# A change to a kernel

A Trainium2 kernel in Tile. Each change is traced through the code before it is run; then its result is given, and at the end why.

## The inputs

From the reference program:

~~~python
D_MODEL = 1024
BATCH = 1
SEQ = 256
DEPTH = 2
DEC_BATCH = 8
DEC_SEQ = 4
PAST_LEN = 256
PAGE_SIZE = 128
N_EVEN = (DEPTH + 1) // 2
N_ODD = DEPTH // 2
HEAD_DIM = 64
N_ATTN_HEADS = (D_MODEL // 2) // HEAD_DIM
ATTN_WIDTH = N_ATTN_HEADS * HEAD_DIM
POOL_WIDTH = D_MODEL // 2
POOL_WINDOWS = (2, 4, 8, 16)
N_POOL_GROUPS = len(POOL_WINDOWS)
POOL_GROUP = POOL_WIDTH // N_POOL_GROUPS
POOL_HIST = max(POOL_WINDOWS) - 1
MOBA_BLOCK = 256
MOBA_TOPK = 3
PROMPT_Q_BLOCK = 16
SAMPLE_Q_BLOCK = 1
ROPE_THETA = 10000.0
SGU_WIDTH = D_MODEL
SGU_CHUNK = 128
N_SGU_GROUPS = 8
SGU_GROUP = SGU_WIDTH // N_SGU_GROUPS
D_FF = 4 * D_MODEL
NORM_EPS = 1e-6
LN_EPS = 1e-5
kernel_name = 'moba_pool_gmlp_hybrid_step'
_first_inputs = setup_inputs
_narrow_inputs = setup_inputs
~~~

The reference program's inputs, by name, type and shape:

~~~text
x_prompt: float32 [1, 256, 1024]
x_sample: float32 [8, 4, 1024]
cache_k: float32 [1, 20, 128, 8, 64]
cache_v: float32 [1, 20, 128, 8, 64]
state_pool: float32 [1, 8, 15, 512]
page_table: int32 [8, 2]
norm_mix: float32 [2, 1024]
w_in_even: float32 [1, 1024, 2048]
w_o_even: float32 [1, 1024, 1024]
w_pool: float32 [1, 4, 128, 128]
pool_scale: float32 [1, 512]
w_in_odd: float32 [1, 1024, 2048]
sgu_ln_g: float32 [1, 1024]
sgu_ln_b: float32 [1, 1024]
sgu_w: float32 [1, 8, 128, 128]
sgu_b: float32 [1, 8, 128]
w_o_odd: float32 [1, 1024, 1024]
norm_ffn: float32 [2, 1024]
w_ffn_up: float32 [2, 1024, 4096]
w_ffn_down: float32 [2, 4096, 1024]
norm_final: float32 [1024]
~~~

## The kernel

This version passes the check below.

~~~python
from contextlib import ExitStack
import numpy as np
import concourse.bass as bass
import concourse.tile as tile
from concourse import mybir
from concourse._compat import with_exitstack
F32 = mybir.dt.float32
F32R = mybir.dt.float32r
I32 = mybir.dt.int32
AF = mybir.ActivationFunctionType
ALU = mybir.AluOpType
AX = mybir.AxisListType
P = 128
D = 1024
KC = D // P
TP = 256
NSEQ = 8
DS = 4
TS = NSEQ * DS
T = TP + TS
HIST = 15
SEG = HIST + DS
PB = HIST + TP
FTW = PB + NSEQ * SEG
NPG = 2
NEG = -3.0e38
RMS_EPS = 1e-6
LN_EPS = 1e-5
BLK = 256
NBLK = 88
NPAGE = 3
WB = 4
WR = 3
IDLE = 9
C_ID, C_MASK, C_SMASK, C_INV = 0, 128, 512, 576
C_W = 640
@with_exitstack
def decoder_step(ctx, tc, w, xt, vecs, rope, consts, kt, vc, pt, state, wpool, sgw, sgws, sgb, lng, lnb,
                 oy, ok, ov, opool, osgu):
    nc = tc.nc
    ve, se, ge, pe = nc.vector, nc.scalar, nc.gpsimd, nc.tensor
    cp = ctx.enter_context(tc.tile_pool(name="cp", bufs=1))
    wp = ctx.enter_context(tc.tile_pool(name="wp", bufs=1))
    xp = ctx.enter_context(tc.tile_pool(name="xp", bufs=1))
    tp = ctx.enter_context(tc.tile_pool(name="tp", bufs=1))
    pp = ctx.enter_context(tc.tile_pool(name="pp", bufs=4, space=bass.MemoryType.PSUM))
    def bank(name, tag="fill"):
        return pp.tile([P, 512], F32, tag=tag, name=name)
    raw, wh, wl = {}, {}, {}
    state_w = {"dma": 0}
    def w_load(upto):
        for b in range(state_w["dma"], min(upto, NBLK)):
            raw[b] = wp.tile([P, 8, BLK], F32, tag="raw", name=f"raw{b}", bufs=WR)
            wh[b], wl[b] = {}, {}
            nc.sync.dma_start(raw[b], w[b].rearrange("p (k c) -> p k c", k=8))
            state_w["dma"] = b + 1
    def w_part(b, k0, k1):
        if b >= NBLK:
            return
        half, o = k0 // 4, 4 * (k0 // 4)
        if half not in wh[b]:
            wh[b][half] = wp.tile([P, 4, BLK], F32R, tag="wh", name=f"wh{b}_{half}", bufs=WB)
            wl[b][half] = wp.tile([P, 4, BLK], F32R, tag="wl", name=f"wl{b}_{half}", bufs=WB)
        src = raw[b][:, k0:k1, :]
        hi, lo = wh[b][half][:, k0 - o:k1 - o, :], wl[b][half][:, k0 - o:k1 - o, :]
        se.activation(hi, src, AF.Copy)
        ve.tensor_sub(lo, src, hi.bitcast(F32))
    def mm(ps, b, m, kc, parts, first, last):
        xhi, xlo = parts
        cols = slice(m * P, (m + 1) * P)
        hi, lo = wh[b][kc // 4][:, kc % 4, cols], wl[b][kc // 4][:, kc % 4, cols]
        pe.matmul(ps, hi, xhi, start=first, stop=False)
        pe.matmul(ps, hi, xlo, start=False, stop=False)
        pe.matmul(ps, lo, xhi, start=False, stop=last)
    def run(b, ps, xs, first=True, last=True, order=range(8), fills={}, apart=False):
        w_load(b + WR)
        if b > 0:
            w_part(b + 1, 4, 8)
        order = list(order)
        if apart:
            steps = [(kc, m) for m in range(2) for kc in order]
        else:
            steps = [(kc, m) for kc in order for m in range(2)]
        for i, (kc, m) in enumerate(steps):
            if i == 8:
                w_part(b + 2, 0, 4)
            if i % 2 == 0:
                for f in fills.get(i // 2, ()):
                    f()
            mm(ps[m], b, m, kc, xs(kc), first and kc == order[0], last and kc == order[-1])
    def block(b, xs, tag="main", **kw):
        ps = [bank(f"ps{b}_{m}", tag)[:, :T] for m in range(2)]
        run(b, ps, xs, **kw)
        return ps
    x = xp.tile([P, KC, T], F32, name="x")
    xh = xp.tile([P, KC, T], F32R, name="xh")
    xl = xp.tile([P, KC, T], F32R, name="xl")
    gv = cp.tile([P, 60], F32, name="gv")
    cst = cp.tile([P, C_W], F32, name="cst")
    ones = cp.tile([P, P], F32, name="ones")
    ident = cst[:, C_ID:C_ID + P]
    G_MIX0, G_MIX1, G_FFN0, G_FFN1, G_FIN, G_LNG, G_LNB, G_PS = 0, 8, 16, 24, 32, 40, 48, 56
    def xs(kc):
        return xh[:, kc, :], xl[:, kc, :]
    norm = {}
    def split_x(kc, g):
        gs = gv[:, g + kc:g + kc + 1]
        se.activation(xh[:, kc, :], x[:, kc, :], AF.Copy, scale=gs)
        ve.scalar_tensor_tensor(xl[:, kc, :], x[:, kc, :], gs, xh[:, kc, :].bitcast(F32),
                                op0=ALU.mult, op1=ALU.subtract)
    def square(kc):
        half = kc // 4
        sq = tp.tile([P, T], F32, tag=f"sq{half}{int(kc % 4 > 0)}", name="sq")
        if half == 0:
            ge.tensor_mul(sq, x[:, kc, :], x[:, kc, :])
        else:
            se.activation(sq, x[:, kc, :], AF.Square)
        if kc % 4 == 0:
            norm[half] = sq
        elif half == 0:
            ge.tensor_add(norm[0], norm[0], sq)
        else:
            ve.tensor_add(norm[1], norm[1], sq)
    def rsqrt(y, v, shape, tag):
        t = tp.tile(shape, F32, tag=tag, name="nt")
        yi = y.bitcast(I32)
        ve.tensor_scalar(yi, v.bitcast(I32), 1, None, op0=ALU.logical_shift_right)
        ve.tensor_scalar(yi, yi, -1.0, float(0x5F3759DF), op0=ALU.mult, op1=ALU.add)
        for _ in range(3):
            ve.scalar_tensor_tensor(t, y, -0.5, y, op0=ALU.mult, op1=ALU.mult)
            ve.tensor_mul(t, t, v)
            ve.scalar_tensor_tensor(y, t, 1.5, y, op0=ALU.add, op1=ALU.mult)
    def finish_norm(r):
        ps = bank("ss")[:, :T]
        pe.matmul(ps, ones, norm[0], start=True, stop=False)
        pe.matmul(ps, ones, norm[1], start=False, stop=True)
        v = tp.tile([P, T], F32, tag="sq01", name="nv")
        ve.tensor_scalar(v, ps, 1.0 / D, RMS_EPS, op0=ALU.mult, op1=ALU.add)
        rsqrt(r, v, [P, T], "sq11")
    def residual(n, ps, g):
        ve.tensor_add(x[:, n, :], ps, x[:, n, :])
        split_x(n, g)
        square(n)
    def ffn(layer, b0, gnext):
        hh = hp.tile([P, 32, T], F32R, name=f"hh{layer}")
        hl = hp.tile([P, 32, T], F32R, name=f"hl{layer}")
        rr = hp.tile([P, T], F32, name="rr")
        def scale():
            finish_norm(rr)
            ge.tensor_mul(rr, rr, rr)
        for b in range(16):
            ps = block(b0 + b, xs, fills={4: [scale]} if b == 1 else {})
            for m in range(2):
                n = 2 * b + m
                act = hp.tile([P, T], F32, tag="act", name="act", bufs=2)
                se.activation(act, ps[m], AF.Relu)
                h = hp.tile([P, T], F32, tag="h", name="h", bufs=2)
                ve.scalar_tensor_tensor(h, ps[m], 0.0, act, op0=ALU.max, op1=ALU.mult)
                se.activation(hh[:, n, :], h, AF.Copy)
                ve.tensor_sub(hl[:, n, :], h, hh[:, n, :].bitcast(F32))
        for mp in range(4):
            ps = [bank(f"pd{layer}_{mp}_{m}", "main")[:, :T] for m in range(2)]
            for kb in range(4):
                run(b0 + 16 + mp * 4 + kb, ps, lambda kc: (hh[:, kb * 8 + kc, :], hl[:, kb * 8 + kc, :]),
                    first=kb == 0, last=kb == 3, apart=kb == 3)
            for m in range(2):
                n = 2 * mp + m
                d = hp.tile([P, T], F32, tag="d", name="d", bufs=2)
                ve.tensor_mul(d, ps[m], rr)
                if gnext is not None:
                    residual(n, d, gnext)
                else:
                    ve.tensor_add(x[:, n, :], d, x[:, n, :])
                    square(n)
    ve.memset(ones, 1.0)
    tick = tp.tile([P, 1], F32, name="tick")
    se.activation(tick, ones[:, 0:1], AF.Copy)
    idle = bank("idle")[:, :P]
    for _ in range(IDLE):
        pe.matmul(idle, ones, ones, start=True, stop=True)
    nc.sync.dma_start(gv, vecs)
    raw[0] = wp.tile([P, 8, BLK], F32, tag="raw", name="raw0", bufs=WR)
    wh[0], wl[0] = {}, {}
    state_w["dma"] = 1
    w0 = w[0].rearrange("p (k c) -> p k c", k=8)
    for k0, k1 in ((0, 1), (1, 2), (2, 4), (4, 6), (6, 8)):
        nc.sync.dma_start(x[:, k0:k1, :], xt[k0:k1].rearrange("k p t -> p k t"))
        nc.sync.dma_start(raw[0][:, k0:k1, :], w0[:, k0:k1, :])
        for kc in range(k0, k1):
            split_x(kc, G_MIX0)
            w_part(0, kc, kc + 1)
    w_load(2)
    w_part(1, 0, 4)
    w_part(1, 4, 8)
    for kc in range(KC):
        square(kc)
    with ExitStack() as actx:
        ap = actx.enter_context(tc.tile_pool(name="ap", bufs=1))
        a2 = actx.enter_context(tc.tile_pool(name="a2", bufs=2))
        rp = ap.tile([P, 2, T], F32, name="rp")
        nc.sync.dma_start(rp, rope)
        ptb = ap.tile([P, NSEQ * NPG], I32, name="ptb")
        nc.gpsimd.dma_start(ptb, bass.AP(tensor=pt.tensor, offset=pt.offset, ap=[[0, P], [1, NSEQ * NPG]]))
        row = ap.tile([P, 1], F32, name="row")
        ge.iota(row, pattern=[[0, 1]], base=0, channel_multiplier=1, allow_small_or_imprecise_dtypes=True)
        idx = ap.tile([P, NSEQ * NPG], I32, name="idx")
        ve.tensor_scalar(idx, ptb, float(P), row, op0=ALU.mult, op1=ALU.add)
        qT = ap.tile([P, 4, T], F32, tag="qT", name="qT")
        kT = ap.tile([P, 4, T], F32, tag="kT", name="kT")
        vT = ap.tile([P, 4, T], F32, tag="vT", name="vT")
        ft = ap.tile([P, 4, FTW], F32, name="ft")
        qbd = ap.tile([P, 4, NSEQ, 2 * DS], F32, name="qbd")
        qb = ap.tile([P, 4, NSEQ, 64], F32R, name="qb")
        pb = ap.tile([P, NPG, NSEQ, 64], F32R, name="pb")
        wpl = ap.tile([P, 4, P], F32, name="wpl")
        ge.memset(qbd, 0.0)
        ge.memset(ft[:, :, 0:HIST], 0.0)
        nc.gpsimd.dma_start(ft[:, :, PB:], state)
        nc.gpsimd.dma_start(wpl, wpool)
        for c in range(4):
            ge.tensor_copy(qb[:, c], qbd[:, 0:1].rearrange("p c s e -> p c (s e)").to_broadcast([P, 8, 64]))
        pages = {}
        def fetch(kind, src, s):
            t = ap.tile([P, NPG, 512], F32, tag="page", name=f"{kind}{s}", bufs=NPAGE)
            for pg in range(NPG):
                i = s * NPG + pg
                nc.gpsimd.indirect_dma_start(
                    out=t[:, pg, :], out_offset=None, in_=src,
                    in_offset=bass.IndirectOffsetOnAxis(ap=idx[:, i:i + 1], axis=0))
            pages[kind, s] = [t]
        def part(kind, s):
            t = pages[kind, s][0]
            hi = ap.tile([P, NPG, 512], F32R, tag="pgh", name=f"{kind}h{s}", bufs=2)
            lo = ap.tile([P, NPG, 512], F32R, tag="pgl", name=f"{kind}l{s}", bufs=2)
            se.activation(hi, t, AF.Copy)
            ve.tensor_sub(lo, t, hi.bitcast(F32))
            pages[kind, s] = [hi, lo]
        def rotate(ps, dst):
            sw = a2.tile([P, T], F32, tag="sw", name="sw")
            for q in range(4):
                se.activation(sw[32 * q:32 * q + 32], ps[32 * (q ^ 1):32 * (q ^ 1) + 32], AF.Copy)
            ve.tensor_mul(dst, ps, rp[:, 0, :])
            ge.tensor_mul(sw, sw, rp[:, 1, :])
            ve.tensor_add(dst, dst, sw)
        def qk(c, psq, psk):
            rotate(psq, qT[:, c, :])
            rotate(psk, kT[:, c, :])
            for j in range(2):
                r = slice(64 * j, 64 * j + 64)
                ge.tensor_copy(qbd[r, c, :, j * DS:(j + 1) * DS], qT[r, c, TP:T].rearrange("p (s q) -> p s q", q=DS))
            hi = qb[:, c, :, c * 8:(c + 1) * 8]
            se.activation(hi, qbd[:, c], AF.Copy)
            ve.tensor_sub(qb[:, c, :, 32 + c * 8:40 + c * 8], qbd[:, c], hi.bitcast(F32))
        PR, PT = {}, {}
        def scores(h):
            c, j = divmod(h, 2)
            r = slice(64 * j, 64 * j + 64)
            ps = bank(f"S{h}")[:, :384]
            pe.matmul(ps[:, 0:128], qT[r, c, 0:128], kT[r, c, 0:128], start=True, stop=True)
            pe.matmul(ps[:, 128:384], qT[r, c, 128:256], kT[r, c, 0:256], start=True, stop=True)
            s = a2.tile([P, 384], F32, tag="S", name="S", bufs=4)
            ve.scalar_tensor_tensor(s, ps, 0.125, cst[:, C_MASK:C_MASK + 384], op0=ALU.mult, op1=ALU.add)
            st = a2.tile([P, 6], F32, tag="st", name="st", bufs=4)
            for i, cols in enumerate((slice(0, 128), slice(128, 384))):
                ve.tensor_reduce(st[:, i:i + 1], s[:, cols], axis=AX.X, op=ALU.max, negate=True)
                se.activation(s[:, cols], s[:, cols], AF.Exp, bias=st[:, i:i + 1], accum_out=st[:, 2 + i:3 + i])
            ve.reciprocal(st[:, 4:6], st[:, 2:4])
            for i, cols in enumerate((slice(0, 128), slice(128, 384))):
                ve.tensor_scalar(s[:, cols], s[:, cols], st[:, 4 + i:5 + i], None, op0=ALU.mult)
            PR[h] = s
        def turn(h):
            ps = bank(f"PT{h}")[:, :384]
            for i in range(3):
                pe.transpose(ps[:, i * P:(i + 1) * P], PR[h][:, i * P:(i + 1) * P], ident)
            PT[h] = ap.tile([P, 384], F32, name=f"PT{h}")
            se.activation(PT[h], ps, AF.Copy)
        sN = ap.tile([TS, NSEQ, 32], F32, name="sN")
        sS = {}
        for g in range(2):
            sS[g] = ap.tile([P, T], F32, name=f"sS{g}")
        def sample_scores_new():
            ps = bank("spn")[:, :256].rearrange("p (c s e) -> p c s e", c=4, s=NSEQ)
            for c in range(4):
                pe.matmul(ps[:TS, c], kT[:, c, TP:T], qbd[:, c].rearrange("p s e -> p (s e)"), start=True, stop=True)
            for c in range(4):
                ve.tensor_copy(sN[:, :, c * 8:(c + 1) * 8], ps[:TS, c])
        def sample_scores(s):
            ps = bank(f"sps{s}")[:64, :256]
            hi, lo = pages["K", s]
            out = ps.rearrange("p (g k) -> p g k", g=NPG)
            for c in range(4):
                cols = slice(c * P, (c + 1) * P)
                if c == 3:
                    pe.matmul(out[0:32], qb[:, c, s, 0:32], lo[:, :, cols], start=False, stop=False)
                pe.matmul(out, qb[:, c, s, :], hi[:, :, cols], start=c == 0, stop=c == 3)
                if c < 3:
                    pe.matmul(out[0:32], qb[:, c, s, 0:32], lo[:, :, cols], start=False, stop=False)
            r = slice(32 * (s % 4), 32 * (s % 4) + 32)
            low = a2.tile([32, 512], F32, tag="low", name="low")[:, :256]
            se.activation(low, ps[32:64], AF.Copy, scale=0.125)
            ve.scalar_tensor_tensor(sS[s // 4][r, 0:256], ps[0:32], 0.125, low, op0=ALU.mult, op1=ALU.add)
        def sample_softmax(g):
            ps = bank(f"sn{g}")[:, :TS]
            pe.transpose(ps, sN[:, 4 * g:4 * g + 4, :].rearrange("p s e -> p (s e)"), ident[:TS, :TS])
            s = sS[g]
            o = C_SMASK + g * TS
            ve.scalar_tensor_tensor(s[:, TP:T], ps, 0.125, cst[:, o:o + TS], op0=ALU.mult, op1=ALU.add)
            st = a2.tile([P, 6], F32, tag="st", name="st", bufs=4)
            ve.tensor_reduce(st[:, 0:1], s, axis=AX.X, op=ALU.max, negate=True)
            se.activation(s, s, AF.Exp, bias=st[:, 0:1], accum_out=st[:, 1:2])
            ve.reciprocal(st[:, 2:3], st[:, 1:2])
            ve.tensor_scalar(s, s, st[:, 2:3], None, op0=ALU.mult)
        pN = ap.tile([TS, 2, P], F32, name="pN")
        def sample_turn(g):
            ps, p = bank(f"sp{g}"), sS[g]
            for pg in range(NPG):
                pe.transpose(ps[:, pg * P:(pg + 1) * P], p[:, pg * P:(pg + 1) * P], ident)
            pe.transpose(ps[:TS, 256:384], p[:, TP:T], ident)
            src = ps[:, :256].rearrange("p (a s e) -> p a s e", a=NPG, s=4)
            for pg in range(NPG):
                hi = pb[:, pg, 4 * g:4 * g + 4, 0:32]
                se.activation(hi, src[:, pg], AF.Copy)
                ve.tensor_sub(pb[:, pg, 4 * g:4 * g + 4, 32:64], src[:, pg], hi.bitcast(F32))
            ve.tensor_copy(pN[:, g, :], ps[:TS, 256:384])
        pol, po = {}, {}
        def pool_window(g, ps):
            wnd = 2 << g
            body = ft[:, g, HIST:PB]
            seg = ft[:, g, PB:].rearrange("p (s w) -> p s w", w=SEG)
            ve.tensor_mul(body, ps[:, 0:TP], r0[:, 0:TP])
            ve.tensor_mul(seg[:, :, HIST:], ps[:, TP:T].rearrange("p (s q) -> p s q", q=DS),
                          r0[:, TP:T].rearrange("p (s q) -> p s q", q=DS))
            cur = ft[:, g, :]
            for lv in range(g + 1):
                d = 1 << lv
                nxt = a2.tile([P, FTW], F32, tag="win", name="win")
                lo = 2 * d - 1
                ge.tensor_add(nxt[:, lo:], cur[:, lo:], cur[:, lo - d:FTW - d])
                cur = nxt
            po[g] = a2.tile([P, 384], F32, tag="S", name=f"po{g}", bufs=4)[:, :T]
            cseg = cur[:, PB:].rearrange("p (s w) -> p s w", w=SEG)
            ve.scalar_tensor_tensor(po[g][:, 16:TP], cur[:, HIST + 16:PB], 1.0 / wnd, body[:, 16:],
                                    op0=ALU.mult, op1=ALU.subtract)
            ve.scalar_tensor_tensor(po[g][:, TP:T].rearrange("p (s q) -> p s q", q=DS), cseg[:, :, HIST:], 1.0 / wnd,
                                    seg[:, :, HIST:], op0=ALU.mult, op1=ALU.subtract)
            early = a2.tile([P, 16], F32, tag="early", name="early")
            ge.tensor_mul(early, cur[:, HIST:HIST + 16], cst[:, C_INV + 16 * g:C_INV + 16 * g + 16])
            ge.tensor_sub(po[g][:, 0:16], early, body[:, 0:16])
        def pool_map(g):
            ps = bank(f"pw{g}")[:, :T]
            pe.matmul(ps, wpl[:, g, :], po[g], start=True, stop=True)
            sc = gv[:, G_PS + g:G_PS + g + 1]
            if not pol:
                pol["h"] = ap.tile([P, 4, T], F32R, tag="vT", name="ph")
                pol["l"] = ap.tile([P, 4, T], F32R, name="pl")
            hi = pol["h"][:, g, :]
            se.activation(hi, ps, AF.Copy, scale=sc)
            ve.scalar_tensor_tensor(pol["l"][:, g, :], ps, sc, hi.bitcast(F32), op0=ALU.mult, op1=ALU.subtract)
        vtok = {}
        def value_turn(i):
            n = (P, P, TS)[i]
            ps = bank(f"vt{i}")
            for c in range(4):
                pe.transpose(ps[:n, c * P:(c + 1) * P], vT[:, c, i * P:i * P + n], ident)
            vtok[i] = ap.tile([n, 512], F32, name=f"vtok{i}")
            se.activation(vtok[i], ps[:n], AF.Copy)
        att = {}
        def prompt_values(c):
            if c == 0:
                att["h"] = ap.tile([P, 4, T], F32R, tag="qT", name="ah")
                att["l"] = ap.tile([P, 4, T], F32R, tag="kT", name="al")
            ps = bank(f"O{c}")[:, :TP]
            for j in range(2):
                h = 2 * c + j
                r = slice(64 * j, 64 * j + 64)
                pe.matmul(ps[r, 0:TP], vtok[0][:, h * 64:(h + 1) * 64], PT[h][:, 0:256], start=True, stop=False)
                pe.matmul(ps[r, 128:TP], vtok[1][:, h * 64:(h + 1) * 64], PT[h][:, 256:384], start=False, stop=True)
            hi = att["h"][:, c, 0:TP]
            se.activation(hi, ps, AF.Copy)
            ve.tensor_sub(att["l"][:, c, 0:TP], ps, hi.bitcast(F32))
        new = ap.tile([P, 4, NSEQ, 2 * DS], F32, name="new")
        asm = ap.tile([P, 4, NSEQ, DS], F32, name="asm")
        rows = {}
        for g in range(2):
            rows[g] = ap.tile([P, 512], F32, name=f"rows{g}")
        def sample_values_new():
            ps = bank("pn")[:, :256].rearrange("p (c s e) -> p c s e", c=4, s=NSEQ)
            for c in range(4):
                pe.matmul(ps[:, c], vtok[2][:, c * P:(c + 1) * P],
                          pN.rearrange("p g (s e) -> p (g s) e", e=32)[:, :, c * 8:(c + 1) * 8], start=True, stop=True)
            se.activation(new, ps, AF.Copy)
        def sample_values(s):
            ps = bank(f"so{s}")[:64]
            hi, lo = pages["V", s]
            pe.matmul(ps, pb[:, 0, s, :], hi[:, 0, :], start=True, stop=False)
            for pg in range(NPG):
                pe.matmul(ps[0:32], pb[:, pg, s, 0:32], lo[:, pg, :], start=False, stop=False)
            pe.matmul(ps, pb[:, 1, s, :], hi[:, 1, :], start=False, stop=True)
            r = slice(32 * (s % 4), 32 * (s % 4) + 32)
            low = a2.tile([32, 512], F32, tag="low", name="lowv")
            se.activation(low, ps[32:64], AF.Copy)
            ve.tensor_add(rows[s // 4][r], ps[0:32], low)
        def sample_out(g):
            for c in range(4):
                ps = bank(f"st{g}{c}")[:, :P]
                pe.transpose(ps, rows[g][:, c * P:(c + 1) * P], ident)
                pv = ps.rearrange("p (s e) -> p s e", s=4)
                for j in range(2):
                    r = slice(64 * j, 64 * j + 64)
                    e = slice(j * DS, (j + 1) * DS)
                    ve.tensor_add(asm[r, c, 4 * g:4 * g + 4], pv[r, :, c * 8 + j * DS:c * 8 + (j + 1) * DS],
                                  new[r, c, 4 * g:4 * g + 4, e])
        def sample_split():
            asf = asm.rearrange("p c s q -> p c (s q)")
            hi = att["h"][:, :, TP:T]
            se.activation(hi, asf, AF.Copy)
            ve.tensor_sub(att["l"][:, :, TP:T], asf, hi.bitcast(F32))
        do = lambda f, *a: (lambda: f(*a))
        r0 = tp.tile([P, T], F32, tag="rstd", name="r0")
        def scale0():
            finish_norm(r0)
            ve.tensor_mul(rp[:, 0, :], rp[:, 0, :], r0)
            ve.tensor_mul(rp[:, 1, :], rp[:, 1, :], r0)
        pq = block(0, xs)
        pk = block(1, xs, fills={1: [scale0]})
        nc.sync.dma_start(cst, consts)
        for c in range(2):
            qk(c, pq[c], pk[c])
        fetch("K", kt, 0)
        pq = block(2, xs, tag="fill")
        fetch("K", kt, 1)
        pk = block(3, xs, fills={5: [do(scores, 0)], 7: [do(scores, 1)]})
        for c in range(2):
            qk(2 + c, pq[c], pk[c])
        nc.gpsimd.dma_start(ok, kT)
        fetch("K", kt, 2)
        part("K", 0)
        pv = block(4, xs, fills={1: [do(scores, 2)], 2: [do(turn, 0)], 3: [do(scores, 3)], 4: [do(turn, 1)],
                                 6: [do(turn, 2), sample_scores_new], 7: [do(scores, 4)]})
        for m in range(2):
            ve.tensor_mul(vT[:, m, :], pv[m], r0)
        part("K", 1)
        def samples(s):
            sample_scores(s)
            if s + 3 < NSEQ:
                fetch("K", kt, s + 3)
            else:
                fetch("V", vc, s - 5)
            if s + 2 < NSEQ:
                part("K", s + 2)
            else:
                part("V", s - 6)
        pv = block(5, xs, fills={0: [do(turn, 3)], 1: [do(samples, 0)], 2: [do(scores, 5)], 3: [do(turn, 4)],
                                 4: [do(samples, 1)], 5: [do(scores, 6)], 6: [do(turn, 5)], 7: [do(samples, 2)]})
        for m in range(2):
            ve.tensor_mul(vT[:, 2 + m, :], pv[m], r0)
        nc.gpsimd.dma_start(ov, vT)
        pc = block(6, xs, fills={0: [do(samples, 3)], 1: [do(scores, 7)], 2: [do(turn, 6)], 3: [do(samples, 4)],
                                 4: [do(value_turn, 0)], 5: [do(samples, 5), do(value_turn, 1)],
                                 6: [do(turn, 7), do(sample_softmax, 0)], 7: [do(samples, 6)]})
        pool_window(2, pc[0])
        pool_window(3, pc[1])
        def values(s):
            sample_values(s)
            if s + 3 < NSEQ:
                fetch("V", vc, s + 3)
            if s + 2 < NSEQ:
                part("V", s + 2)
        pc = block(7, xs, apart=True,
                   fills={0: [do(value_turn, 2)], 1: [do(samples, 7)], 2: [do(prompt_values, 0)],
                          3: [do(sample_softmax, 1)], 4: [do(sample_turn, 0)], 5: [do(prompt_values, 1)],
                          6: [do(values, 0)], 7: [do(sample_turn, 1)]})
        pool_window(0, pc[0])
        pool_window(1, pc[1])
        nc.gpsimd.dma_start(opool, ft[:, :, TP:])
        values(1)
        pool_map(2)
        prompt_values(2)
        values(2)
        prompt_values(3)
        sample_values_new()
        values(3)
        pool_map(3)
        values(4)
        sample_out(0)
        values(5)
        pool_map(0)
        values(6)
        pool_map(1)
        values(7)
        sample_out(1)
        sample_split()
        def oin(kc):
            src = att if kc < 4 else pol
            return src["h"][:, kc % 4, :], src["l"][:, kc % 4, :]
        for b in range(4):
            ps = block(8 + b, oin, order=(4, 5, 6, 7, 0, 1, 2, 3), apart=b == 3)
            for m in range(2):
                residual(2 * b + m, ps[m], G_FFN0)
    with ExitStack() as hctx:
        hp = hctx.enter_context(tc.tile_pool(name="hp0", bufs=1))
        ffn(0, 12, G_MIX1)
    with ExitStack() as actx:
        ap = actx.enter_context(tc.tile_pool(name="gp", bufs=1))
        wt = ap.tile([P, 8, P], F32, name="wt")
        wts = ap.tile([TS, 8, TS], F32, name="wts")
        bs = ap.tile([P, 8, P], F32, name="bs")
        lgb = ap.tile([TS, 2, D], F32, name="lgb")
        nc.gpsimd.dma_start(wt, sgw)
        nc.gpsimd.dma_start(wts, sgws)
        nc.gpsimd.dma_start(bs, bass.AP(tensor=sgb.tensor, offset=sgb.offset, ap=[[0, P], [1, 8 * P]]))
        nc.gpsimd.dma_start(lgb[:, 0], bass.AP(tensor=lng.tensor, offset=lng.offset, ap=[[0, TS], [1, D]]))
        nc.gpsimd.dma_start(lgb[:, 1], bass.AP(tensor=lnb.tensor, offset=lnb.offset, ap=[[0, TS], [1, D]]))
        ge.affine_select(out=wt, in_=wt, pattern=[[0, 8], [1, P]], compare_op=ALU.is_ge, fill=0.0, base=0,
                         channel_multiplier=-1)
        ge.affine_select(out=wts, in_=wts, pattern=[[0, 8], [1, TS]], compare_op=ALU.is_ge, fill=0.0, base=0,
                         channel_multiplier=-1)
        def row_sums():
            for i in range(2):
                ps = bank(f"rw{i}")
                pe.matmul(ps, ones, wt[:, 4 * i:4 * i + 4, :].rearrange("p g t -> p (g t)"), start=True, stop=True)
                for g in range(4 * i, 4 * i + 4):
                    ve.scalar_tensor_tensor(bs[:, g, :], ps[:, (g % 4) * P:(g % 4 + 1) * P],
                                            gv[:, G_LNB + g:G_LNB + g + 1], bs[:, g, :], op0=ALU.mult, op1=ALU.add)
        sizes = (P, P, TS)
        vg = [ap.tile([n, D], F32, name=f"vg{i}") for i, n in enumerate(sizes)]
        bn = ap.tile([P, 3, 2, 6], F32, name="bn")
        mv = ap.tile([P, 4, 3], F32, name="mv")
        mva = ap.tile([P, 3, 2], F32, name="mva")
        ge.memset(mva, 1.0)
        b0 = 44
        r1 = tp.tile([P, T], F32, tag="rstd", name="r1")
        def gelu(ps, tag, bufs):
            t = ap.tile([P, T], F32, tag="gt", name="gt", bufs=2)
            ve.tensor_mul(t, ps, r1)
            o = ap.tile([P, T], F32, tag=tag, name=tag, bufs=bufs)
            se.activation(o, t, AF.Gelu_apprx_tanh)
            return o
        vts = []
        def gate_turn(hb, i):
            n = sizes[i]
            ps = bank(f"gt{hb}_{i}")
            for c in range(4):
                pe.transpose(ps[:n, c * P:(c + 1) * P], vts[4 * hb + c][:, i * P:i * P + n], ident)
            se.activation(vg[i][:, hb * 512:(hb + 1) * 512], ps[:n], AF.Copy)
            ve.bn_stats(bn[:n, i, hb, :], vg[i][:, hb * 512:(hb + 1) * 512])
        def layer_norm():
            for i, n in enumerate(sizes):
                ve.bn_aggr(mva[:n, i, :], bn[:n, i].rearrange("p a b -> p (a b)"))
            ve.tensor_scalar(mv[:, 0, :], mva[:, :, 1], LN_EPS, None, op0=ALU.add)
            rsqrt(mv[:, 1, :], mv[:, 0, :], [P, 3], "lt")
            for i, n in enumerate(sizes):
                ve.tensor_scalar(vg[i], vg[i], mva[:n, i, 0:1], mv[:n, 1, i:i + 1], op0=ALU.subtract, op1=ALU.mult)
            so = ap.tile([TS, D], F32, name="so")
            ge.tensor_mul(so, vg[2], lgb[:, 0])
            ge.tensor_add(so, so, lgb[:, 1])
            nc.gpsimd.dma_start(osgu, so)
        us, mix = [], {}
        zh = ap.tile([P, 8, T], F32R, name="zh")
        zl = ap.tile([P, 8, T], F32R, name="zl")
        def spatial(g):
            ps = bank(f"mx{g}")
            cs = slice(g * P, (g + 1) * P)
            for n in range(2):
                pe.matmul(ps[:, n * P:(n + 1) * P], vg[n][:, cs], wt[:, g, :], start=True, stop=True)
            pe.matmul(ps[:, TP:T], vg[2][:, cs], wts[:, g, :], start=True, stop=True)
            mix[g] = ap.tile([P, T], F32, name=f"mix{g}")
            lg = gv[:, G_LNG + g:G_LNG + g + 1]
            ve.scalar_tensor_tensor(mix[g][:, 0:TP].rearrange("p (n t) -> p n t", n=2),
                                    ps[:, 0:TP].rearrange("p (n t) -> p n t", n=2), lg,
                                    bs[:, g:g + 1, :].to_broadcast([P, 2, P]), op0=ALU.mult, op1=ALU.add)
            ve.scalar_tensor_tensor(mix[g][:, TP:T].rearrange("p (s q) -> p s q", q=DS),
                                    ps[:, TP:T].rearrange("p (s q) -> p s q", q=DS), lg,
                                    bs[:, g:g + 1, 0:DS].to_broadcast([P, NSEQ, DS]), op0=ALU.mult, op1=ALU.add)
        def gate(g):
            z = ap.tile([P, T], F32, tag="z", name="z", bufs=2)
            ve.tensor_mul(z, us[g], mix[g])
            se.activation(zh[:, g, :], z, AF.Copy)
            ve.tensor_sub(zl[:, g, :], z, zh[:, g, :].bitcast(F32))
        turns = lambda hb: [do(gate_turn, hb, i) for i in range(3)]
        vfills = {0: {6: [do(finish_norm, r1)]}, 2: {1: [row_sums], 5: turns(0)}}
        for b in range(4):
            ps = block(b0 + b, xs, tag="fill" if b == 1 else "main", fills=vfills.get(b, {}))
            vts += [gelu(ps[m], "gv_", 5) for m in range(2)]
        ufills = {0: {5: turns(1), 6: [layer_norm]},
                  2: {i: [do(spatial, i - 4)] for i in range(4, 8)},
                  3: {**{i: [do(spatial, i + 4)] for i in range(4)}, **{i: [do(gate, i - 4)] for i in range(4, 8)}}}
        for b in range(4):
            ps = block(b0 + 4 + b, xs, fills=ufills.get(b, {}), apart=b == 3)
            us += [gelu(ps[m], "gu", 8) for m in range(2)]
        for g in range(4, 8):
            gate(g)
        for b in range(4):
            ps = block(b0 + 8 + b, lambda kc: (zh[:, kc, :], zl[:, kc, :]), apart=b == 3)
            for m in range(2):
                residual(2 * b + m, ps[m], G_FFN1)
    with ExitStack() as hctx:
        hp = hctx.enter_context(tc.tile_pool(name="hp1", bufs=1))
        ffn(1, 56, None)
        ve.tensor_add(norm[0], norm[0], norm[1])
        y = hp.tile([P, KC, T], F32, name="y")
        for n in range(KC):
            se.activation(y[:, n, :], x[:, n, :], AF.Copy, scale=gv[:, G_FIN + n:G_FIN + n + 1])
        ss = bank("fs")[:, 0:3]
        v = hp.tile([P, 2, 3], F32, name="fv")
        ve.memset(v, 1.0)
        for i, n in enumerate(sizes):
            pe.matmul(ss[:n, i:i + 1], norm[0][:, i * P:i * P + n], ones[:, 0:1], start=True, stop=True)
        ve.tensor_scalar(v[:, 0, 0:2], ss[:, 0:2], 1.0 / D, RMS_EPS, op0=ALU.mult, op1=ALU.add)
        ve.tensor_scalar(v[:TS, 0, 2:3], ss[:TS, 2:3], 1.0 / D, RMS_EPS, op0=ALU.mult, op1=ALU.add)
        rsqrt(v[:, 1, :], v[:, 0, :], [P, 3], "lt")
        rb = bank("rb")[:, :T]
        for i, n in enumerate(sizes):
            pe.matmul(rb[:, i * P:i * P + n], v[:n, 1, i:i + 1].to_broadcast([n, P]), ident[:n, :n],
                      start=True, stop=True)
        rs = hp.tile([P, T], F32, name="rs")
        se.activation(rs, rb, AF.Copy)
        for i, n in enumerate((0, 5, 1, 2, 6, 3, 4, 7)):
            if n in (5, 6):
                ge.tensor_mul(y[:, n, :], y[:, n, :], rs)
            else:
                ve.tensor_mul(y[:, n, :], y[:, n, :], rb)
            nc.sync.dma_start(oy[n], y[:, n, :])
def _blocks(a, rows_first):
    k, m = a.shape
    b = a.reshape(k // D, 8, P, m // BLK, BLK)
    b = b.transpose(0, 3, 2, 1, 4) if rows_first else b.transpose(3, 0, 2, 1, 4)
    return b.reshape(-1, P, 8 * BLK)
def _rope():
    pos = np.concatenate([np.arange(TP), TP + np.tile(np.arange(DS), NSEQ)]).astype(np.float32)
    inv = (10000.0 ** (-np.arange(0, 64, 2) / 64)).astype(np.float32)
    r = np.arange(P) % 64
    ang = pos[None, :] * inv[r % 32][:, None]
    return np.stack([np.cos(ang), np.where(r[:, None] < 32, -1, 1) * np.sin(ang)], axis=1).astype(np.float32)
def _constants():
    c = np.zeros((P, C_W), np.float32)
    c[:, C_ID:C_ID + P] = np.eye(P, dtype=np.float32)
    i = np.arange(P)
    tri = np.where(i[None, :] <= i[:, None], 0.0, NEG).astype(np.float32)
    c[:, C_MASK:C_MASK + P] = tri
    c[:, C_MASK + 256:C_MASK + 384] = tri
    j = np.arange(TS)
    for g in range(2):
        ok = (j[None, :] // DS == 4 * g + i[:, None] // 32) & (j[None, :] % DS <= i[:, None] % DS)
        c[:, C_SMASK + g * TS:C_SMASK + (g + 1) * TS] = np.where(ok, 0.0, NEG)
    for g in range(4):
        c[:, C_INV + 16 * g:C_INV + 16 * (g + 1)] = 1.0 / np.minimum(np.arange(16) + 1, 2 << g)
    return c
_OUTS = {
    "oy": (8, P, T), "ok": (P, 4, T), "ov": (P, 4, T), "opool": (P, 4, FTW - TP), "osgu": (TS, D),
}
def kernel(**inputs):
    import concourse.bacc as _bacc
    from concourse.bass_utils import run_bass_kernel_spmd as _run
    a = {k: np.asarray(v) for k, v in inputs.items()}
    ca = np.ascontiguousarray
    win, won = a["w_in_even"][0], a["w_in_odd"][0]
    ev = _blocks(win, True)
    od = _blocks(won, True)
    w = np.concatenate([
        ev[[0, 2, 1, 3, 4, 5, 7, 6]],
        _blocks(a["w_o_even"][0], True),
        _blocks(a["w_ffn_up"][0], True),
        _blocks(a["w_ffn_down"][0], False),
        od[4:], od[:4],
        _blocks(a["w_o_odd"][0], True),
        _blocks(a["w_ffn_up"][1], True),
        _blocks(a["w_ffn_down"][1], False),
    ])
    xt = np.concatenate([a["x_prompt"].reshape(TP, D), a["x_sample"].reshape(TS, D)]).T.reshape(KC, P, T)
    vecs = np.concatenate([
        a["norm_mix"].reshape(16, P), a["norm_ffn"].reshape(16, P), a["norm_final"].reshape(8, P),
        a["sgu_ln_g"].reshape(8, P), a["sgu_ln_b"].reshape(8, P), a["pool_scale"].reshape(4, P),
    ]).T
    npg = a["cache_k"].shape[1]
    kt = a["cache_k"][0].reshape(npg, P, 4, P).transpose(0, 3, 2, 1).reshape(npg * P, 512)
    sgw = a["sgu_w"][0].transpose(2, 0, 1)
    sgws = np.zeros((TS, 8, TS), np.float32)
    for s in range(NSEQ):
        sgws[s * DS:(s + 1) * DS, :, s * DS:(s + 1) * DS] = sgw[:DS, :, :DS]
    arrays = {
        "w": w, "xt": xt, "vecs": vecs, "rope": _rope(), "consts": _constants(), "kt": kt,
        "vc": a["cache_v"][0].reshape(npg * P, 512),
        "pt": a["page_table"].reshape(-1).astype(np.int32),
        "state": np.pad(a["state_pool"][0].reshape(NSEQ, HIST, 4, P).transpose(3, 2, 0, 1),
                        ((0, 0), (0, 0), (0, 0), (0, DS))).reshape(P, 4, NSEQ * SEG),
        "wpool": a["w_pool"][0].transpose(1, 0, 2),
        "sgw": sgw, "sgws": sgws, "sgb": a["sgu_b"].reshape(-1),
        "lng": a["sgu_ln_g"].reshape(-1), "lnb": a["sgu_ln_b"].reshape(-1),
    }
    arrays = {k: ca(v) for k, v in arrays.items()}
    nc = _bacc.Bacc("TRN2", target_bir_lowering=False, num_devices=1)
    args = {}
    for name, v in arrays.items():
        args[name] = nc.dram_tensor(name, v.shape, mybir.dt.from_np(v.dtype), kind="ExternalInput").ap()
    for name, shape in _OUTS.items():
        args[name] = nc.dram_tensor(name, shape, F32, kind="ExternalOutput").ap()
    with tile.TileContext(nc) as tc:
        decoder_step(tc, **args)
    r = _run(nc, [arrays], core_ids=[0]).results[0]
    y = r["oy"].reshape(D, T).T
    k = r["ok"].transpose(2, 1, 0).reshape(T, 8, 64)
    v = r["ov"].transpose(2, 1, 0).reshape(T, 8, 64)
    p = r["opool"].transpose(2, 1, 0).reshape(-1, 512)
    return (
        ca(y[:TP]).reshape(1, TP, D), ca(y[TP:]).reshape(NSEQ, DS, D),
        ca(k[:TP]).reshape(1, 1, TP, 8, 64), ca(v[:TP]).reshape(1, 1, TP, 8, 64),
        ca(k[TP:]).reshape(1, NSEQ, DS, 8, 64), ca(v[TP:]).reshape(1, NSEQ, DS, 8, 64),
        ca(p[:HIST]).reshape(1, 1, HIST, 512), ca(p[HIST:].reshape(1, NSEQ, SEG, 512)[:, :, DS:]),
        r["osgu"].reshape(1, NSEQ, DS, D),
    )
~~~

## The check

Each version is built for the chip and then run in the instruction-level simulator with its race detector on. The run must end, and the outputs must be finite and agree with the reference within bounds. A version can fail by a data race, a semaphore race, a deadlock, NaN or inf, wrong values, a read of memory that it has not written, or a refusal by the build. The simulator fills memory that was never written with NaN and refuses most reads of bytes that still belong to an earlier tile. Tile gives a tile its slot at its first write; tiles of one tag take their slots in the order in which the code first writes them, while other ready work may be reordered; a deadlock over slots is found when the kernel is built.

## Change 1, to the kernel above

~~~diff
--- before.py
+++ after.py
@@ -695,7 +695,7 @@
         args[name] = nc.dram_tensor(name, v.shape, mybir.dt.from_np(v.dtype), kind="ExternalInput").ap()
     for name, shape in _OUTS.items():
         args[name] = nc.dram_tensor(name, shape, F32, kind="ExternalOutput").ap()
-    with tile.TileContext(nc) as tc:
+    with tile.TileContext(nc, linearize=True) as tc:
         decoder_step(tc, **args)
     r = _run(nc, [arrays], core_ids=[0]).results[0]
     y = r["oy"].reshape(D, T).T
~~~

### Trace

1. The diff has one hunk. `tile.TileContext(nc)` becomes `tile.TileContext(nc, linearize=True)`. No buffer, bank, tag, shape or index is edited. The argument governs how the traced instructions are ordered. Its implementation is not printed. By its name it holds instructions to a single line, the traced one.

2. Question: does anything numeric depend on order? Operands and accumulation flags stay. Each matmul group in `mm` keeps its `start` and `stop`. Serial order only adds waits, so values and overlap hazards do not worsen. What remains is slots: in traced order, a first write must find a slot whose old tile has no later reader.

3. Tag `raw`, 3 slots. `run(b)` calls `w_load(b + WR)`, so run 0 writes raw2 with raw0 and raw1 live. Run 1 writes raw3 into raw0's slot, and raw0 was last read by `w_part(0, 7, 8)` before the blocks. Run 40 writes raw42 over raw39, last read by `w_part(39, 4, 8)` in run 38. At run 87 nothing is loaded. This tag closes in traced order.

4. Tags `page`, `pgh` and `pgl`. `samples(0)` scores page 0, fetches K3 into K0's slot (K0 already split), then `part("K", 2)` takes the pgh slot of K0 after `sample_scores(0)`. `samples(7)` scores K7, fetches V2 and splits V1 into K7's slot. `values(0)` then reads V0 and splits V2. These close.

5. Tag `S`, 4 slots. The order is scores 0, 1, 2, turn 0, scores 3, turn 1, turn 2, scores 4, turn 3, scores 5, turn 4, scores 6, turn 5, scores 7, turn 6, turn 7. At most 3 are live. The four `po` tiles follow. Tag `gv_` has 5 slots: 4 tiles exist when `turns(0)` in block 46 reads them, and the next 4 come afterwards. `ah`, `al` and `ph` follow the last reads of qT, kT and vT. All close.

6. Tags `wh` and `wl`, 4 half-block slots each. On an ordinary run, for example b=1: the start holds 1_0, 1_1, 2_0, and `w_part(2, 4, 8)` writes 2_1 into 0_1's slot. At i=8 the steps (kc, m) have finished kc 0..3, so 1_0 has no later reader and `w_part(3, 0, 4)` gets its slot.

7. The same tags with `apart=True`, first at `pc = block(7, xs, apart=True, ...)`. The steps are `for m in range(2) for kc in order`: i=0..7 is m=0 with kc 0..7, and i=8..15 is m=1. At i=8, `if i == 8: w_part(b + 2, 0, 4)` traces the first write of wh9_0. Live are wh7_0, wh7_1, wh8_0 (written in run 6) and wh8_1 (written at the start of run 7): four of four.

8. Is any of those four finished? wh7_0 is read by steps 8..11 and wh7_1 by steps 12..15, all traced after the write. wh8 is read in block 8. Nothing is free. Without linearizing, the matmuls of m=1 are other ready work and may run ahead of the waiting activation, release wh7_0 and let it go. In a strict line, the `se.activation(hi, src, AF.Copy)` for wh9_0 waits for a release that depends on the matmuls at i=8..11, and these wait behind the activation. That is a cycle.

9. Reversed order in blocks 8 to 10, `order=(4, 5, 6, 7, 0, 1, 2, 3)`: at i=8 half 1 of b is finished, so a slot frees there. Block 11 has `apart=True` and repeats the count of step 7. So do the `kb == 3` runs of `ffn`. Runs 86 and 87 alone escape, as b+2 reaches 88 and `w_part` returns.

10. PSUM tags `fill` and `main`, 4 banks each: in block 7 `main` holds two, and every fill drains its bank inside its own function. Block 2 holds two `fill` banks while block 3's `scores` take and drain the others. These close.

11. The only finding is the slot cycle first met at block 7, over wh and wl. It is certain on a strict traced order, because no other order is then available, and it would be found while the kernel is built. Doubt remains only over whether the argument chains traced order or merely the order chosen after slot allocation. The forecast is a deadlock over slots.

Verdict before the run: it deadlocks (chance of passing: 14 in 100).

### Result

The version deadlocked.

~~~text
DeadlockException: Deadlock detected!
Tile wh9_0_1212 (needed by I-1214, InstActivation from kernel.py::66) is waiting for a slot of tag 'wh' of pool 'wp' (bufs=4); all of that tag's slots are held by wh7_0_808, wh7_1_908, wh8_0_1001, wh8_1_1137.
If the tiles on a line above must be live at the same time, raise bufs= for their tag or give some of them another tag.
  line 698, in kernel: with tile.TileContext(nc, linearize=True) as tc:
~~~

## Trying a fix

Steps 7 and 8 hold. In block 7 the apart=True run traces w_part(9, 0, 4) at i == 8, and I-1214 at kernel.py::66 needs wh9_0. wh7_0, wh7_1, wh8_0 and wh8_1 fill bufs=4. The traced line puts the matmuls that release wh7_0 behind that write.

~~~diff
--- before.py
+++ after.py
@@ -83,5 +83,5 @@
             steps = [(kc, m) for kc in order for m in range(2)]
         for i, (kc, m) in enumerate(steps):
-            if i == 8:
+            if i == (12 if apart else 8):
                 w_part(b + 2, 0, 4)
             if i % 2 == 0:
~~~

At i == 12 an apart run has finished both passes over its first-ordered half, so one wh slot and one wl slot are free. That covers block 11 with its reversed order, blocks 51 and 55, and the kb == 3 runs. The other half frees before the next run starts. No space or arithmetic changes. A recount of page, S, gv_ and PSUM tags finds no second cycle; unprinted details of linearize are the main risk. Chance of passing: 86 in 100.

The patched version passed the check.

The run confirms that starting the split at `i == 12` in `apart` runs gives a build that passes with `linearize=True` kept; the patched version was not run on a chip. The cycle is cured, with no ordering edge added beyond the moved trace position. Given up is lead: in those runs the next half block is split four steps later. No single `apart` run was tested alone, and no further place needs mending.

## Why change 1 failed

The deciding rule comes from the check's text on slots: a tile gets its slot at its first write. In a strict line, every last use of the tile that gives up the slot must therefore be traced before that write. At `if i == 8:` this held only where the steps interleave the two values of m, since half of the block is then finished.

Before the change, the m=1 matmuls, which do not need the new half, could be ordered ahead of the waiting write. That freedom protected these lines, and `linearize=True` removed it.

On a chip. The build stops while the instructions are being ordered, so no program exists and nothing reaches a chip.

The trace in hindsight. Steps 7 and 8 decided it and hold.

Step 9 is false in "Runs 86 and 87 alone escape": among the runs with `apart=True` only 87 escapes. Run 86 has kb=2 and uses the interleaved order, in which other runs escape too. The step also leaves out blocks 51 and 55, which are `apart` as well. Step 3 errs in a detail: when run 0 writes raw2, raw0 and raw1 have no later reader, since `w_part(1, 4, 8)` also precedes the blocks; its conclusion for the tag stands.

The doubt in step 11, whether the argument holds the build to traced order, is settled as far as this tag: the stop comes where traced order predicts it. Step 1 had rested that on the argument's name. The failing build never reached the later `apart` runs; the patched version passes through them with `linearize=True` kept, which also bears out the conclusion of steps 3 to 5 and 10 that the other tags close, and that of step 6 for `wh` and `wl` on ordinary runs.

To carry over. When a change forces Tile to keep traced order, count for each tag the tiles with a later use at every first write, above all where a prefetch write is traced before the last reads of the slot it needs, as in the `apart=True` runs.
